# A change to a kernel

A Trainium2 kernel in raw Bass. Each change is traced through the code before it is run; then its result is given, and at the end why.

## The inputs

From the reference program:

~~~python
D_MODEL = 1024
BATCH = 1
SEQ = 256
DEPTH = 2
N_MIXERS = 2
HEAD_DIM = 64
FOX_HEADS = D_MODEL // HEAD_DIM
DIL_HEADS = D_MODEL // HEAD_DIM
DIL_CONFIGS = ((128, 1), (512, 4), (2048, 16))
N_DIL_GROUPS = len(DIL_CONFIGS)
ROPE_THETA = 500000.0
ROPE_DIM = HEAD_DIM // 4
D_FF = 2816
Q_BLOCK = 128
EPS = 1e-6
MACARON_WEIGHT = 0.5
N_SUBLAYERS = 3
N_FOX_LAYERS = (DEPTH + 1) // 2
N_DIL_LAYERS = DEPTH // 2
FOX_IN = 3 * FOX_HEADS * HEAD_DIM + FOX_HEADS
DIL_IN = N_DIL_GROUPS * 3 * DIL_HEADS * HEAD_DIM
D_MIX = D_MODEL
C_CONV = D_MIX // 4
NSA_HEADS = 4
C_NSA = NSA_HEADS * HEAD_DIM
C_SGU = D_MIX // 4
C_POOL = D_MIX // 4
CONV_K = 31
CMP_LEN = 32
CMP_STRIDE = 16
SEL_LEN = 64
SEL_TOPK = 16
WINDOW = 512
SGU_CHUNK = 128
SGU_GROUPS = 4
POOL_WINDOWS = (2, 4, 8, 16)
FFN_DIM = 2816
FFN_CONV_K = 3
ROPE_THETA_2 = 10000.0
RMS_EPS = 1e-6
LN_EPS = 1e-5
NEG_INF = -1e30
FORCE_SCORE = 1e6
N_IN = 2 * C_CONV + C_NSA + 6 * HEAD_DIM + 3 * NSA_HEADS + 2 * C_SGU + C_POOL
def setup_inputs(seed=0):
    out = dict(first_inputs(seed))
    for name, value in second_inputs(seed + 1).items():
        if name != "x":
            out[name + "_2"] = value
    return out
def setup_inputs(seed=0):
    import zlib
    import numpy as np
    out = dict(_drawn_inputs(seed))
    spreads = {}
    factors = {'mod_b': 3.858,
     'norm_g': 5.755,
     'fox_q_g': 8.0,
     'fox_k_g': 8.0,
     'dil_q_g': 8.0,
     'dil_k_g': 8.0,
     'conv_dw_b_2': 90.253,
     'conv_ln_b_2': 200.0,
     'nsa_pe_k_2': 64.0,
     'nsa_pe_v_2': 20.953,
     'sgu_ln_g_2': 24.744,
     'sgu_ln_b_2': 64.0,
     'norm_mix_pre_2': 5.233,
     'norm_mix_post_2': 6.956,
     'norm_ffn_pre_2': 4.793,
     'norm_ffn_post_2': 6.844,
     'conv_ln_g_2': 64.0,
     'nsa_ck_w1_2': 8.0,
     'nsa_ck_w2_2': 8.0,
     'nsa_cv_w1_2': 3.291,
     'sgu_b_2': 8.0,
     'pool_scale_2': 8.0,
     'ffn_conv_b_2': 8.0}
    for name, (base, spread) in spreads.items():
        noise = np.random.default_rng([zlib.crc32(name.encode()), seed]).standard_normal(out[name].shape)
        drawn = base * np.exp(spread * noise) if base else spread * noise
        out[name] = __import__('jax').numpy.asarray(drawn.astype(out[name].dtype))
    for name, factor in factors.items():
        out[name] = (out[name] * factor).astype(out[name].dtype)
    return out
~~~

## The kernel

This version passes the check below. Parts that the changes do not touch are left out, as marked.

~~~python
from contextlib import ExitStack
import numpy as np
import concourse.bass as bass
from concourse import mybir
F32 = mybir.dt.float32
F32R = mybir.dt.float32r
I32 = mybir.dt.int32
ALU = mybir.AluOpType
ACT = mybir.ActivationFunctionType
AX = mybir.AxisListType
P = 128
T = 256
NT = T // P
D = 1024
KC = D // P
# ... lines 16 to 18 left out
FF = 2816
UPS = FF // 256
FC = FF // P
STEP = 4096
HALF, QUARTER = STEP // 2, STEP // 4
SLOTS = 4
SPLITS = 4
LEAD = 3
TAIL = 3
RING = 2
UPQ, DOWNQ = 4 * UPS, FC
# ... lines 30 to 34 left out
MOD_FOX = MOD_UP * UPS + 14
MOD_FFN = MOD_FOX + 22
MOD_FFN2 = MOD_FFN + MOD_UP * UPS + 14
MOD_SPAN = {0: (0, MOD_FOX), 1: (MOD_FFN, MOD_FFN2), 2: (MOD_FFN2, MODS)}
# ... lines 39 to 50 left out
UNIT_AT = {u: n for n, u in enumerate(UNITS)}
# ... lines 52 to 60 left out
FAR = 1.0e30
ROUND = 1.5 * 2.0 ** 23
TWO_PI = (6.28125, 1.93500518798828125e-3, 3.0199159819e-7)
PHASES = [("ffn0", UPQ + DOWNQ), ("fox", 4 * 6), ("fox_out", 8), ("ffn1", UPQ + DOWNQ),
          ("ffn2", UPQ + DOWNQ), ("dil", 4 * 6 * GROUPS), ("dil_out", 8), ("ffn3", UPQ + DOWNQ),
          ("mix0", 16), ("mix0_out", 8), ("ffn4", UPQ + DOWNQ),
          ("mix1", 16), ("mix1_out", 8), ("ffn5", UPQ + DOWNQ)]
BASE, QUARTERS = {}, 0
for _name, _n in PHASES:
    BASE[_name] = QUARTERS
    QUARTERS += _n
HALVES = QUARTERS // 2
# ... lines 73 to 78 stand in the diff
QKT = {"kv": 0, "q": 1, "qr": 3, "keys": 5}
FOX_STEPS = (("qk", 0), ("qk", 1), ("v", 0), ("qk", 2), ("v", 1), ("qk", 3))
FOX_END = {(what, i): 4 * j + 3 for j, (what, i) in enumerate(FOX_STEPS)}
FOX_QK = {6: 0, 10: 1, 18: 2, 25: 3}
FOX_S = {10: 0, 12: 1, 14: 2, 16: 3, 20: 4, 22: 5, 26: 6, 27: 7}
FOX_T = {11: 0, 13: 1, 15: 2, 17: 3, 21: 4, 23: 5, 27: 6, 28: 7}
FOX_V = {12: 0, 14: 1, 16: 2, 18: 3, 22: 4, 24: 5, 28: 6, 29: 7}
FOX_O = {23: (0, 0, 2, 4), 24: (1, 2, 4, 5), 26: (2, 4, 6, 6), 29: (3, 6, 7, 6), 30: (4, 7, 8, 7)}
FOX_MOD = (0, 1, 2, 3, 5, 6, 7, 9, 10, 11, 12, 13, 14, 15, 17, 18, 19, 20, 21, 22, 24, 25)
PT_BANK = (6, 6, 6, 6, 6, 6, 6, 4)
OT_FOX = len(FOX_O)
DIL_AT = (768, 0)
# ... lines 91 to 93 left out
for _name, _n in [("mod_b", LAYERS * 72), ("norm_g", LAYERS * 24), ("mix_pre", LAYERS * 8), ("ffn_pre", LAYERS * 8),
                  ("conv_w", LAYERS * TAPS * 2), ("conv_b", LAYERS * 2), ("conv_g", LAYERS * 2), ("conv_lb", LAYERS * 2),
                  ("pool_s", LAYERS * 2), ("fc_w", LAYERS * 3 * 44), ("fc_b", LAYERS * 44), ("sgu_b", LAYERS * 4),
                  ("c", KC)]:
# ... lines 98 to 114 left out
class Tick:
    def __init__(self, eng, sem):
        self.eng, self.sem, self.n, self.it, self.per, self.start = eng, sem, 0, None, 0, 0
    def mark(self, ins):
        ins.then_inc(self.sem, 1)
        self.n += 1
    def settle(self, back=0):
        v = self.n - back
        self.eng.wait_ge(self.sem, v if self.it is None else self.it * self.per + v)
    def enter(self, it, per):
        self.it, self.per, self.start = it, per, self.n
    def leave(self, turns):
        assert self.n - self.start == self.per, (self.n - self.start, self.per)
        self.it, self.n = None, self.start + turns * self.per
def build(nc, a, out):
    ctx = ExitStack()
    with ctx:
        def sb(name, shape, dt=F32):
            return ctx.enter_context(nc.sbuf_tensor(name, shape, dt))
        def sem(name):
            return ctx.enter_context(nc.semaphore(name))
        ARENA = 23040
        WF = KC * HEADS
        sizes = [("ring", SLOTS * HALF), ("w_hi", SPLITS * QUARTER), ("hT", KC * T), ("h_hi", KC * T), ("arena", ARENA),
                 ("wf", WF), ("wf_hi", WF)]
        slab_at, slab_n = {}, 0
        for n_, w_ in sizes:
            slab_at[n_] = slab_n
            slab_n += w_
        sb("slab", [P, slab_n])
        slab_base = nc.sbuf_base - 4 * slab_n
        def over(name, at, shape, dt=F32):
            return nc.alloc_sbuf_tensor_at(name, shape, dt, offset=slab_base + 4 * at)
        ring = over("ring", slab_at["ring"], [P, SLOTS, HALF])
        ring_lo = over("ring_lo", slab_at["ring"], [P, SLOTS, HALF], F32R)
# ... lines 150 to 155 stand in the diff
        hid_lo = over("hid_lo", slab_at["arena"] + FC * T, [P, FC * T], F32R)
        hid_whole = over("hid_whole", slab_at["arena"] + FC * T, [P, FC * T])
        wf = over("wf", slab_at["wf"], [P, KC, HEADS])
        wf_lo = over("wf_lo", slab_at["wf"], [P, KC, HEADS], F32R)
        wf_hi = over("wf_hi", slab_at["wf_hi"], [P, KC, HEADS], F32R)
        x = sb("x", [P, NT, D])
        xn = sb("xn", [P, NT, D])
        gate = sb("gate", [P, 3, D])
        wa, wb, wc = sb("wa", [P, 1024]), sb("wb", [P, 1024]), sb("wc", [P, 1024])
        cols = sb("cols", [P, NCOLS])
        rows = sb("rows", [P, NROWS])
        konst = sb("konst", [P, NKONST])
        pos = sb("pos", [P, NT], I32)
        cact = sb("cact", [P, KC])
        modcol = sb("modcol", [P, 3, 2, KC])
# ... lines 171 to 179 left out
        ps = ctx.enter_context(nc.psum_tensor("ps", [P, 8, 512], F32))
# ... lines 181 to 189 left out
        mring = arena[:, A0 + 6 * D:A0 + 6 * D + MRING * QUARTER].rearrange("p (h n) -> p h n", h=MRING)
# ... lines 191 to 197 left out
        sel_r = over("sel_r", slab_at["arena"] + 7680, [HEADS, HEADS * P], F32R)[:, :]
        fox_pT = [arena[:, 9728 + i * FW:9728 + (i + 1) * FW] for i in range(2)]
        ncum_hi = over("ncum_hi", slab_at["arena"] + 10496, [HEADS, T], F32R)
        ncum_lo = over("ncum_lo", slab_at["arena"] + 10496 + T, [HEADS, T], F32R)
        DIL_W = GROUPS * (T + P)
        dil_bufs = dict(qT=arena[:, 0:6144], kT=arena[:, 6144:12288], v=arena[:, 12288:18432], s=arena[:, 18432:23040])
        dil_pT = [[arena[:, 18432 + 3 * DIL_W + g * FW:18432 + 3 * DIL_W + (g + 1) * FW] for g in range(GROUPS)],
                  [wa[:, 0:FW], wa[:, FW:2 * FW], wb[:, 0:FW]]]
        dil_oT = xn[:, :, :].rearrange("p t (c n) -> p (t c) n", n=T)
        mod_first = [arena[:, at:at + D] for at in [i * D for i in range(11)] + [A0 + i * D for i in range(2, 5)]] + [wa[:, :], wb[:, :]]
# ... lines 208 to 229 left out
        zg = wa[:, :].rearrange("p (t n) -> p t n", t=NT)
        vn = wb[:, 0:512].rearrange("p (t n) -> p t n", t=NT)
# ... lines 232 to 242 left out
        slot_full = [sem(f"slot_full{i}") for i in range(SLOTS)]
        w_hi_ready, w_lo_ready, w_lo_pool = sem("w_hi_ready"), sem("w_lo_ready"), sem("w_lo_pool")
        part_done = sem("part_done")
        quarter_done = sem("quarter_done")
        cols_in, x_in, konst_in, late_in, gate_in, mix_in = [sem(n) for n in ("cols_in", "x_in", "konst_in", "late_in", "gate_in", "mix_in")]
        first_in = [sem(f"first_in{i}") for i in range(4 * FIRST)]
        crow_in, crow_ready = sem("crow_in"), sem("crow_ready")
        mod_in = [sem(f"mod_in{i}") for i in range(MRING)]
        mod_used = sem("mod_used")
        col_ready = sem("col_ready")
        gate_sum, gate_ready = sem("gate_sum"), sem("gate_ready")
        cact_ready = sem("cact_ready")
# ... lines 255 to 260 stand in the diff
        f_sum, f_copied, f_T, f_abs, f_ln, lf_ready, cum_sum, cum_ready = [sem(n) for n in ("f_sum", "f_copied", "f_T", "f_abs", "f_ln", "lf_ready", "cum_sum", "cum_ready")]
        cum_hi, sel_ready = sem("cum_hi"), sem("sel_ready")
        sq_ready, ss_ready, rs_ready, qk_read, qn_ready, qk_T, qk_copied, v_copied = [sem(n) for n in ("sq_ready", "ss_ready", "rs_ready", "qk_read", "qn_ready", "qk_T", "qk_copied", "v_copied")]
        s_done, max_ready, exp_ready, p_T, pT_dve, pT_act, o_sum, o_ready = [
            sem(n) for n in ("s_done", "max_ready", "exp_ready", "p_T", "pT_dve", "pT_act", "o_sum", "o_ready")]
        o_T, oT_hi, oT_lo = sem("o_T"), sem("oT_hi"), sem("oT_lo")
        od_sum, od_kept, rl_ready, od_ready, od_hi, od_lo = [sem(n) for n in ("od_sum", "od_kept", "rl_ready", "od_ready", "od_hi", "od_lo")]
        hid_hi_ready, wf_hi_ready, wf_ready = sem("hid_hi_ready"), sem("wf_hi_ready"), sem("wf_ready")
        a_sig, a_gated, a_T, cv_ready, c_copied, d_copied, b_gelu = [sem(n) for n in ("a_sig", "a_gated", "a_T", "cv_ready", "c_copied", "d_copied", "b_gelu")]
        rot_ready, conv_ready, q_T, qkT_ready, blk_ready = [sem(n) for n in ("rot_ready", "conv_ready", "q_T", "qkT_ready", "blk_ready")]
        hid_sum, hid_ready, kv_sum, kv_ready = [sem(n) for n in ("hid_sum", "hid_ready", "kv_sum", "kv_ready")]
        pool_sum, pool_copied, pool_mix, pool_hi, pool_out = [sem(n) for n in ("pool_sum", "pool_copied", "pool_mix", "pool_hi", "pool_out")]
        vn_ready, sgu_sum, sgu_ready, sgu_T, sgu_hi, sgu_out = [sem(n) for n in ("vn_ready", "sgu_sum", "sgu_ready", "sgu_T", "sgu_hi", "sgu_out")]
        ns_done, nmax_ready, nexp_ready, nw_ready, np_ready, np_T, npT_copied, no_sum, no_hi, no_out = [
            sem(n) for n in ("ns_done", "nmax_ready", "nexp_ready", "nw_ready", "np_ready", "np_T", "npT_copied", "no_sum", "no_hi", "no_out")]
        mu_sum, cd_ready, csq_ready, var_sum, cn_ready, conv_hi, conv_out = [sem(n) for n in ("mu_sum", "cd_ready", "csq_ready", "var_sum", "cn_ready", "conv_hi", "conv_out")]
        yms_ready, zvar_ready, zstd_ready, cstd_ready = [sem(n) for n in ("yms_ready", "zvar_ready", "zstd_ready", "cstd_ready")]
        stored = sem("stored")
        block = ctx.enter_context(nc.Block())
        def val(it, c, per=RING):
            return c if it is None else it * per + c
# ... lines 282 to 284 left out
        TURNQ = 4 * RING
        PEEL, TURNS = UPS % RING, UPS // RING
        @block.sync
        def _(sp):
            for n in range(4 * FIRST):
                sp.dma_start(mod_first[n], a["mod"][n // 4, :, n % 4 * QUARTER:(n % 4 + 1) * QUARTER]).then_inc(first_in[n], 16)
            for h in range(SLOTS):
                sp.dma_start(ring[:, h, :], a["stream"][h, :, :]).then_inc(slot_full[h], 16)
            whole = HALVES // SLOTS
            with sp.Fori(1, whole) as i:
                for r in range(SLOTS):
                    sp.wait_ge(quarter_done, i * (2 * SLOTS) + 2 * (r - SLOTS + 1))
                    sp.dma_start(ring[:, r, :], a["stream"][i * SLOTS + r, :, :]).then_inc(slot_full[r], 16)
            for h in range(whole * SLOTS, HALVES):
                sp.wait_ge(quarter_done, 2 * (h - SLOTS + 1))
                sp.dma_start(ring[:, h % SLOTS, :], a["stream"][h, :, :]).then_inc(slot_full[h % SLOTS], 16)
# ... lines 301 to 305 left out
        def _(pool):
# ... lines 307 to 312 left out
            def split(f):
                q0 = BASE[f"ffn{f}"] + 5
                def step(j, it):
                    q = q0 + 4 * j
                    pool.wait_ge(w_hi_ready, val(it, q + 1, TURNQ))
                    slot, cs = (q // 2) % SLOTS, slice((q % 2) * QUARTER, (q % 2 + 1) * QUARTER)
                    nc.gpsimd.tensor_tensor(ring_lo[:, slot, cs], ring[:, slot, cs], w_hi[:, q % SPLITS, :], ALU.subtract).then_inc(w_lo_pool, 1)
# ... lines 320 to 324 left out
            def mod_load(q, r):
                pool.dma_start(mring[:, r, :], a["mod"][q, :, r * QUARTER:(r + 1) * QUARTER]).then_inc(mod_in[r], 16)
# ... lines 327 to 359 left out
        def _(pe):
            def low_part(q, it, per):
                before = sum(p < q for p in POOL_Q)
                mine = sum(q <= p < q + per for p in POOL_Q)
                if q in POOL_Q:
                    pe.wait_ge(w_lo_pool, val(it, before + 1, mine))
                else:
                    pe.wait_ge(w_lo_ready, val(it, q + 1 - before, per - mine))
            def quarter(q, it, per, lhs, out_of, first, last, ends=False):
                low_part(q, it, per)
                slot, half, buf = (q // 2) % SLOTS, (q % 2) * QUARTER, q % SPLITS
                order = [(i, tt) for tt in range(NT) for i in range(2)] if ends else [(i, tt) for i in range(2) for tt in range(NT)]
                for n, (i, tt) in enumerate(order):
                    hi = w_hi[:, buf, i * 512:(i + 1) * 512]
                    lo = ring_lo[:, slot, half + i * 512:half + (i + 1) * 512]
                    x_hi, x_lo = lhs(i, tt)
                    dst = out_of(i, tt)
                    nc.tensor.matmul(dst, x_lo, hi, start=first(i), stop=False)
                    nc.tensor.matmul(dst, x_hi, lo, start=False, stop=False)
                    mm = nc.tensor.matmul(dst, x_hi, hi, start=False, stop=last(i))
                    if ends and n in (1, 2):
                        mm.then_inc(part_done, 1)
                mm.then_inc(quarter_done, 1)
            def up(q, bank, it=None, per=0, fresh=None, after=None):
                for r in range(4):
                    def lhs(i, tt):
# ... lines 386 to 388 left out
                        return h_hi[:, 2 * r + i, ts], h_lo[:, 2 * r + i, ts]
                    quarter(q + r, it, per, lhs, lambda i, tt: ps[:, bank + tt, :],
# ... lines 391 to 393 left out
            def up_turned(q, bank, it, per, fresh):
                for r in range(4):
                    low_part(q + r, it, per)
                    slot, half, buf = ((q + r) // 2) % SLOTS, ((q + r) % 2) * QUARTER, (q + r) % SPLITS
                    for i in range(2):
                        if fresh is not None:
                            pe.wait_ge(fresh[0], fresh[1] + 2 * r + i + 1)
                        for b in range(4):
                            o = i * 512 + b * P
                            hi, lo = w_hi[:, buf, o:o + P], ring_lo[:, slot, half + o:half + o + P]
                            x_hi, x_lo = h_hi[:, 2 * r + i, :], h_lo[:, 2 * r + i, :]
                            dst = ps[:, bank + b // 2, (b % 2) * T:(b % 2 + 1) * T]
                            nc.tensor.matmul(dst, hi, x_lo, start=(r == 0 and i == 0 and b % 2 == 0), stop=False)
# ... lines 407 to 412 stand in the diff
                quarter(q + kk, None, 0, lhs, lambda i, tt: ps[:, bank + 2 * tt + i, :], lambda i: kk == 0, lambda i: kk == count - 1, kk == count - 1)
            def down_last(q, count, parts, bank, late=None):
                tail = range(count - TAIL, count)
                def three(kk, tt, i):
                    slot, half, buf = ((q + kk) // 2) % SLOTS, ((q + kk) % 2) * QUARTER, (q + kk) % SPLITS
                    x_hi, x_lo = parts(kk, tt)
                    hi = w_hi[:, buf, i * 512:(i + 1) * 512]
                    lo = ring_lo[:, slot, half + i * 512:half + (i + 1) * 512]
                    dst = ps[:, bank + 2 * tt + i, :]
                    nc.tensor.matmul(dst, x_lo, hi, start=False, stop=False)
                    nc.tensor.matmul(dst, x_hi, lo, start=False, stop=False)
                    return nc.tensor.matmul(dst, x_hi, hi, start=False, stop=(kk == count - 1))
                for kk in tail:
                    if late is not None and kk == late[0]:
                        pe.wait_ge(late[1], late[2])
                    low_part(q + kk, None, 0)
# ... lines 429 to 434 left out
                for kk in tail:
                    three(kk, 1, 1).then_inc(quarter_done, 1)
            def h_parts(kk, tt):
                return h_hi[:, kk, tt * P:(tt + 1) * P], h_lo[:, kk, tt * P:(tt + 1) * P]
# ... lines 439 to 441 left out
            def norm(m):
                def turn(c, tt):
                    b, o = norm_at(m, c)
                    return nc.tensor.transpose(ps[:, b, o + tt * P:o + (tt + 1) * P], xn[:, tt, c * P:(c + 1) * P], ident)
                for tt in range(NT):
                    for c in range(KC):
# ... lines 448 to 451 left out
                        mm = turn(c, tt)
                        if tt == 1:
                            mm.then_inc(norm_T, 1)
            def gates(layer, s, bank=6):
                pe.wait_ge(mod_used, UNIT_AT["gate", layer, s, 7] + 1)
                for half in range(2):
                        g = 6 * layer + 2 * s + half
                        if g >= 2:
                            pe.wait_ge(gate_ready, g - 1)
                        o = g % ACCS * 512
                        nc.tensor.matmul(ps[:, bank + half, :], ones, accs[:, o:o + 512], start=True, stop=True).then_inc(gate_sum, 1)
            def ffn(f, conv, m):
                q0 = BASE[f"ffn{f}"]
                v0 = UPS * (f - 4) if conv else UPS * f
# ... lines 466 to 471 stand in the diff
                    step(j, None)
                with pe.Fori(ahead, TURNS) as it:
                    for r in range(RING):
                        step(PEEL + r, it)
                pe.wait_ge(fconv_ready if conv else h_ready, v0 + UPS - 1)
                for kk in range(DOWNQ):
# ... lines 478 to 483 stand in the diff
                down_last(q0 + UPQ, DOWNQ, hid_parts, DOWN_BANK)
            def qkv(q0, z0, w0, groups, m):
                def turn_qk(z, it):
                    pe.wait_ge(qn_ready, val(it, z + 1, 4))
                    pe.wait_ge(qk_copied, val(it, z, 4))
                    for pr in range(4):
                        for tt in range(NT):
                            o = (pr % 2) * T + tt * P
                            mm = nc.tensor.transpose(ps[:, 6 + pr // 2, o:o + P], wb[:, tt * 512 + pr * P:tt * 512 + (pr + 1) * P], ident)
                    mm.then_inc(qk_T, 1)
                def group(it):
                    for j in range(6):
                        if j >= 2:
                            pe.wait_ge(qk_read, val(it, z0 + j - 1, 4))
                        else:
                            pe.wait_ge(v_copied, val(it, w0 + j - 1, 2))
# ... lines 500 to 504 left out
            def fox():
                def logits():
                    pe.wait_ge(norm_lo, 8 * 2)
                    pe.wait_ge(wf_ready, 1)
                    for k in range(KC):
                        out = ps[0:HEADS, 4, 0:T]
                        nc.tensor.matmul(out, wf_lo[:, k, :], h_hi[:, k, :], start=(k == 0), stop=False)
                        nc.tensor.matmul(out, wf_hi[:, k, :], h_lo[:, k, :], start=False, stop=False)
                        mm = nc.tensor.matmul(out, wf_hi[:, k, :], h_hi[:, k, :], start=False, stop=(k == KC - 1))
# ... lines 514 to 524 left out
                def turn_qk(z):
# ... lines 526 to 532 left out
                    for w in range(2):
                        for pr in range(2):
                            for tt in range(NT):
                                o, i = pr * T + tt * P, tt * 512 + w * 256 + pr * P
                                mm = nc.tensor.transpose(ps[:, (6 if z < 2 else 4) + w, o:o + P], wb[:, i:i + P], ident)
# ... lines 538 to 879 left out
        def _(act):
            tick = Tick(act, act_tick)
            def split(first, end, it=None, per=0):
                for q in range(first, min(end, QUARTERS)):
                    half = q // 2
                    if q % 2 == 0 or q == first:
                        act.wait_ge(slot_full[half % SLOTS], val(it, 16 * (half // SLOTS + 1), 16 * (per // (2 * SLOTS))))
                    if q >= SPLITS:
                        act.wait_ge(quarter_done, val(it, q - SPLITS + 1, per))
                    nc.scalar.activation(w_hi[:, q % SPLITS, :], ring[:, half % SLOTS, (q % 2) * QUARTER:(q % 2 + 1) * QUARTER],
                                         ACT.Copy).then_inc(w_hi_ready, 1)
            def split_step(q, it=None, per=0):
                split(q + LEAD, q + LEAD + 4, it, per)
# ... lines 893 to 910 left out
            def norm_parts(m):
# ... lines 912 to 915 left out
                for c in range(KC):
# ... lines 917 to 920 left out
                    if m < 6:
                        ins = nc.scalar.activation(h_hi[:, c, :], ps[:, b, o:o + T], ACT.Identity, bias=modcol[:, m % 3, 0, c:c + 1],
                                                   scale=modcol[:, m % 3, 1, c:c + 1])
                    else:
                        g = (COLS["mix_pre"] if m % 2 == 0 else COLS["ffn_pre"]) + 8 * ((m - 6) // 2) + c
                        ins = nc.scalar.activation(h_hi[:, c, :], ps[:, b, o:o + T], ACT.Copy, scale=cols[:, g:g + 1])
# ... lines 927 to 931 left out
            def down_split(f):
                q0 = BASE[f"ffn{f}"] + UPQ
                turned = q0 + DOWNQ // 2 - 1 + SPLITS
                split(q0 + LEAD, turned)
                keep_hi(f, UPS - 1, None)
# ... lines 937 to 939 left out
                    nc.scalar.activation(rope[:, :, :, :].rearrange("p w t n -> p (w t n)"),
                                         rtmp[:, 0:2, :].rearrange("p w n -> p (w n)"), ACT.Sin).then_inc(rope_ready, 1)
                    turned += 6
                split(turned, q0 + DOWNQ + LEAD - 2)
            def keep_hi(f, j, it):
                act.wait_ge(h_ready, val(it, UPS * f + j + 1))
                o, half = val(it, j * 512, RING * 512), (j % 2) * 512
                nc.scalar.activation(hid_hi[:, bass.ds(o, 512)], wb[:, half:half + 512], ACT.Copy).then_inc(hid_hi_ready, 1)
            def ffn(f):
                q0 = BASE[f"ffn{f}"]
                def step(j, it):
                    u, b = UPS * f + j, UP_BANKS[j % 2]
# ... lines 952 to 960 stand in the diff
                    for r in range(RING):
                        step(PEEL + r, it)
                down_split(f)
            def ffn_conv(f):
                q0, v0 = BASE[f"ffn{f}"], UPS * (f - 4)
                def gelu(j, it):
                    v = v0 + j
                    act.wait_ge(fgate_ready, val(it, v + 1))
                    nc.scalar.activation(wc[:, 0:512], wb[:, 0:512], ACT.Gelu_apprx_tanh).then_inc(gelu_ready, 1)
                def step(j, it):
                    q = q0 + 4 * j + 4
                    split(q, q + 2, it, TURNQ)
                    if j > 0:
                        gelu(j - 1, it)
                    split(q + 2, q + 4, it, TURNQ)
# ... lines 976 to 981 left out
                gelu(UPS - 1, None)
                split(q0 + UPQ + 4, q0 + UPQ + DOWNQ + LEAD - 2)
            def qkv(q0, z0, w0, bufs, groups):
                def group(it):
                    def at(c, per):
                        return c if it is None else it * per + c
                    def copy_qk(z, j):
                        act.wait_ge(qk_T, at(z + 1, 4))
                        buf = bufs["qT"] if j < 2 else bufs["kT"]
                        o = at((j % 2) * 1024, PAIRS * T)
                        nc.scalar.activation(buf[:, bass.ds(o, 1024)], psf[:, 6 * 512:8 * 512], ACT.Copy).then_inc(qk_copied, 1)
                    for j in range(6):
                        split_step(q0 + 4 * j, it, 24)
                        act.wait_ge(quarter_done, at(q0 + 4 * j + 4, 24))
                        b = UP_BANKS[j % 2]
                        if j < 4:
                            act.wait_ge(qk_read, at(z0 + j, 4))
                            nc.scalar.activation(wa[:, :], psf[:, b * 512:(b + 2) * 512], ACT.Square, scale=HD ** -0.5).then_inc(sq_ready, 1)
                            act.wait_ge(ss_ready, at(z0 + j + 1, 4))
                            nc.scalar.activation(rs16[:, :], ss16[:, :], ACT.Sqrt, bias=eps_col).then_inc(rs_ready, 1)
                        else:
                            for tt in range(NT):
                                o = at(tt * D + (j - 4) * 512, 2048)
                                ins = nc.scalar.activation(bufs["v"][:, bass.ds(o, 512)], ps[:, b + tt, :], ACT.Copy)
# ... lines 1006 to 1010 left out
            def fox():
                def squares(z):
                    b = UP_BANKS[FOX_STEPS.index(("qk", z)) % 2]
                    act.wait_ge(quarter_done, BASE["fox"] + FOX_END["qk", z] + 1)
                    act.wait_ge(qk_T, z)
                    nc.scalar.activation(wb[:, :], psf[:, b * 512:(b + 2) * 512], ACT.Copy).then_inc(qk_read, 1)
                    act.wait_ge(qk_read, z + 1)
                    nc.scalar.activation(wa[:, :], wb[:, :], ACT.Square, scale=HD ** -0.5).then_inc(sq_ready, 1)
# ... lines 1019 to 1021 left out
                def keep_v(i):
                    b = UP_BANKS[FOX_STEPS.index(("v", i)) % 2]
                    act.wait_ge(quarter_done, BASE["fox"] + FOX_END["v", i] + 1)
                    for tt in range(NT):
                        o = tt * D + i * 512
                        ins = nc.scalar.activation(fox_v[:, o:o + 512], ps[:, b + tt, :], ACT.Copy)
                    ins.then_inc(v_copied, 1)
                def keep_qk(z):
# ... lines 1030 to 1032 left out
                    nc.scalar.activation(fox_qT[:, o], ps[:, b, :], ACT.Copy, scale=HD ** -0.5)
                    nc.scalar.activation(fox_kT[:, o], ps[:, b + 1, :], ACT.Copy).then_inc(qk_copied, 1)
# ... lines 1035 to 1044 left out
                def keep_out(i, c0, c1, bank):
                    act.wait_ge(o_T, i + 1)
                    nc.scalar.activation(h_hi[:, c0:c1, :].rearrange("p c t -> p (c t)"), ps[:, bank, 0:(c1 - c0) * T], ACT.Copy).then_inc(oT_hi, 1)
                for n in range(33):
# ... lines 1049 to 1056 left out
                    if n == 8:
                        act.wait_ge(late_in, 16)
                        nc.scalar.activation(sel_r, sel, ACT.Copy).then_inc(sel_ready, 1)
# ... lines 1060 to 1071 left out
            def attention(G, a_0, bufs):
# ... lines 1073 to 1075 left out
                for h in range(HEADS + 3):
                    if h >= 4 and h % 2 == 0:
                        p = h // 2 - 2
                        act.wait_ge(od_ready, p + 1)
                        nc.scalar.activation(h_hi[:, p, :], dil_oT[:, p, :], ACT.Copy).then_inc(od_hi, 1)
# ... lines 1081 to 1088 left out
                    if 1 <= h <= HEADS:
# ... lines 1090 to 1092 left out
                        nc.scalar.activation(dil_pT[(h - 1) % 2][2], psf[:, DIL_PT + 1024:DIL_PT + 1024 + FW], ACT.Copy).then_inc(pT_act, 1)
                    if h >= 3 and h % 2 == 1:
                        p = (h - 3) // 2
                        act.wait_ge(od_sum, p + 1)
                        nc.scalar.activation(dil_oT[:, p, :], psf[:, DIL_O[p % 2]:DIL_O[p % 2] + T], ACT.Copy).then_inc(od_kept, 1)
            def attention_out(k, name):
                split(BASE[name] + 4, BASE[name] + 8 + LEAD - 2)
            def mixer(l):
# ... lines 1101 to 1122 left out
                act.wait_ge(quarter_done, q0 + 4)
                nc.scalar.activation(wb[:, 0:512].rearrange("p (t n) -> p t n", t=NT), ps[:, bA:bA + 2, C2:2 * C2], ACT.Sigmoid).then_inc(a_sig, 1)
                split(q0 + 7, q0 + 9)
                act.wait_ge(a_T, l + 1)
                nc.scalar.activation(cv[:, :, TAPS - 1:CVW], ps[:, 6, :].rearrange("p (c t) -> p c t", c=2), ACT.Copy).then_inc(cv_ready, 1)
                split(q0 + 9, q0 + 11)
                act.wait_ge(quarter_done, q0 + 8)
                nc.scalar.activation(cq[:, :, 0:C2], ps[:, bC:bC + 2, 0:C2], ACT.Copy, scale=HD ** -0.5)
                nc.scalar.activation(cq[:, :, C2:512], ps[:, bC:bC + 2, C2:512], ACT.Copy).then_inc(c_copied, 1)
                split(q0 + 11, q0 + 12)
                act.wait_ge(q_T, 2 * l + 1)
                nc.scalar.activation(qkT[:, 0:3 * T], psf[:, bA * 512:bA * 512 + 3 * T], ACT.Copy).then_inc(qkT_ready, 1)
                split(q0 + 12, q0 + 14)
                act.wait_ge(q_T, 2 * l + 2)
                nc.scalar.activation(qkT[:, 3 * T:7 * T], psf[:, bC * 512:bC * 512 + 4 * T], ACT.Copy).then_inc(qkT_ready, 1)
                split(q0 + 14, q0 + 15)
                act.wait_ge(quarter_done, q0 + 12)
                nc.scalar.activation(gt[:, :, :], ps[:, bD:bD + 2, 384:396], ACT.Sigmoid)
                nc.scalar.activation(dv[:, :, :], ps[:, bD:bD + 2, 0:384], ACT.Copy).then_inc(d_copied, 1)
# ... lines 1142 to 1148 left out
                nc.scalar.activation(pT, ps[:, 7, :], ACT.Copy).then_inc(pool_copied, 1)
# ... lines 1150 to 1152 left out
                act.wait_ge(quarter_done, q0 + 16)
# ... lines 1154 to 1170 left out
                nc.scalar.activation(h_hi[:, 4:6, :].rearrange("p c t -> p (c t)"), ps[:, 6, :], ACT.Copy).then_inc(sgu_hi, 1)
# ... lines 1172 to 1175 left out
                nc.scalar.activation(h_hi[:, 2:4, :].rearrange("p c t -> p (c t)"), ps[:, 7, :], ACT.Copy).then_inc(no_hi, 1)
                act.wait_ge(var_sum, l + 1)
                nc.scalar.activation(wb[:, 0:T], ps[:, 6, T:2 * T], ACT.Sqrt, bias=ln_eps_col).then_inc(cstd_ready, 1)
# ... lines 1179 to 1184 left out
                nc.scalar.activation(h_hi[:, 0:2, :], hT[:, 0:2, :], ACT.Copy).then_inc(conv_hi, 1)
                split(q0 + 23, q0 + 24 + LEAD - 2)
            def post_norm(end, k, bank):
# ... lines 1188 to 1198 left out
                act.wait_ge(quarter_done, end)
# ... lines 1200 to 1207 left out
            nc.scalar.activation(crow, crow, ACT.Silu).then_inc(crow_ready, 1)
            act.wait_ge(cols_in, 16)
            nc.scalar.activation(cact[:, :], cols[:, COLS["c"]:COLS["c"] + KC], ACT.Silu).then_inc(cact_ready, 1)
# ... lines 1211 to 1213 left out
            nc.scalar.activation(wf_hi[:, :, :], wf[:, :, :], ACT.Copy).then_inc(wf_hi_ready, 1)
# ... lines 1215 to 1244 left out
        def _(dve):
# ... lines 1246 to 1249 left out
            def split(first, end, it=None, per=0):
                for q in range(first, min(end, QUARTERS)):
                    if q in POOL_Q:
                        continue
                    dve.wait_ge(w_hi_ready, val(it, q + 1, per))
                    slot, cs = (q // 2) % SLOTS, slice((q % 2) * QUARTER, (q % 2 + 1) * QUARTER)
                    v.tensor_tensor(ring_lo[:, slot, cs], ring[:, slot, cs], w_hi[:, q % SPLITS, :], ALU.subtract).then_inc(w_lo_ready, 1)
            def split_step(q, it=None, per=0):
                split(q + LEAD, q + LEAD + 4, it, per)
            def norm(m):
                for tt in range(NT):
# ... lines 1261 to 1263 left out
                    for half in (slice(0, 512), slice(512, D)):
                        v.tensor_scalar(xn[:, tt, half], x[:, tt, half], rstd[:, tt:tt + 1], None, ALU.mult).then_inc(xn_ready, 1)
# ... lines 1266 to 1291 left out
            def mod_gate(t, layer, s, i):
                half, r = i // 4, i % 4
# ... lines 1294 to 1317 left out
            def mod_turn(t, it, n):
# ... lines 1319 to 1321 left out
                dve.wait_ge(mod_in[t % 4], val(it, t // 4 * 16 + 16, 16))
                dve.wait_ge(mod_used, val(it, t - 1, 4))
# ... lines 1324 to 1326 left out
                if n == 3:
                    dve.wait_ge(mod_used, val(it, t + 1, 4))
                    tick.mark(v.tensor_copy(modraw[:, bass.ds(val(it, at - 3, 4), 4)], modfew))
# ... lines 1330 to 1334 left out
            def mod_cols(layer, s):
# ... lines 1336 to 1341 left out
                tick.mark(v.tensor_tensor(modcol[:, s, :, :].rearrange("p w c -> p (w c)"), raw, cols[:, b:b + 16], ALU.add))
                tick.settle()
                v.scalar_tensor_tensor(out=modcol[:, s, 1, :], in0=modcol[:, s, 1, :], scalar=1.0, in1=cols[:, g:g + 8],
                                       op0=ALU.add, op1=ALU.mult).then_inc(col_ready, 1)
                dve.wait_ge(col_ready, k)
            def gates(layer, s, bank=6):
                for half in range(2):
                        dve.wait_ge(gate_sum, 6 * layer + 2 * s + half + 1)
                        g = gate[:, s, half * 512:(half + 1) * 512]
                        v.tensor_tensor(g, ps[:, bank + half, :], g, ALU.add).then_inc(gate_ready, 1)
            def update(u, end, s, weight, bank):
                w = (wa, wb)
                for tt, lo, hi in ((0, 0, D), (1, 0, 512), (1, 512, D)):
                    if hi == 512:
# ... lines 1356 to 1358 left out
                    else:
                        dve.wait_ge(quarter_done, end)
                    o = (bank + 2 * tt) * 512
                    tick.mark(v.scalar_tensor_tensor(out=w[tt][:, lo:hi], in0=psf[:, o + lo:o + hi], scalar=weight, in1=gate[:, s, lo:hi],
                                                     op0=ALU.mult, op1=ALU.mult))
                    tick.settle()
                    v.tensor_tensor(x[:, tt, lo:hi], x[:, tt, lo:hi], w[tt][:, lo:hi], ALU.add).then_inc(x_half if hi == 512 else x_ready, 1)
            def update_normed(k, s, bank):
                w = (wa, wb)
                for tt in range(NT):
# ... lines 1369 to 1371 left out
                    for lo, hi in ((0, D),) if tt == 0 else ((0, 512), (512, D)):
                        tick.settle()
                        tick.mark(v.scalar_tensor_tensor(out=w[tt][:, lo:hi], in0=psf[:, o + lo:o + hi], scalar=rstd[:, 2 + tt:3 + tt],
                                                         in1=gate[:, s, lo:hi], op0=ALU.mult, op1=ALU.mult))
                        tick.settle()
                        v.tensor_tensor(x[:, tt, lo:hi], x[:, tt, lo:hi], w[tt][:, lo:hi], ALU.add).then_inc(x_half if hi == 512 else x_ready, 1)
            def ffn(f):
                q0 = BASE[f"ffn{f}"]
                mod = f in MOD_SPAN
                peel, turn = PEEL, RING
                t0, t1 = MOD_SPAN[f] if mod else (0, 0)
                def keep(j, it):
                    dve.wait_ge(hid_hi_ready, val(it, UPS * f + j + 1, turn))
                    o, half = val(it, j * 512, turn * 512), (j % 2) * 512
                    v.tensor_tensor(hid_lo[:, bass.ds(o, 512)], wb[:, half:half + 512], hid_hi[:, bass.ds(o, 512)], ALU.subtract).then_inc(hid_ready_all, 1)
                def step(j, it):
                    u, b = UPS * f + j, UP_BANKS[j % 2]
                    for r in range(4):
                        split(q0 + 4 * j + LEAD + r, q0 + 4 * j + LEAD + r + 1, it, 4 * turn)
                        if mod and r % 2 == 1:
                            t = t0 + MOD_UP * j + r // 2
                            if it is None:
# ... lines 1394 to 1408 stand in the diff
                d0 = q0 + UPQ
                turned = d0 + DOWNQ // 2 - 1 + SPLITS
                if mod:
                    mod_cols(*((0, 1), (1, 0), (1, 1))[f])
                rest = list(range(t0 + MOD_UP * UPS, t1)) if mod else []
                for q in range(d0 + LEAD, d0 + DOWNQ + LEAD - 2):
                    if q == turned:
                        keep(UPS - 1, None)
                        if f == 2:
                            angles(0)
                    if f == 2 and q == turned + 3:
                        angles(1)
# ... lines 1421 to 1432 left out
            def ffn_conv(f):
                q0, v0, l = BASE[f"ffn{f}"], UPS * (f - 4), f - 4
                acc = wb[:, :].rearrange("p (c t) -> p c t", c=4)
                def conv(j, it, pair):
                    b = UP_BANKS[j % 2]
                    dve.wait_ge(quarter_done, val(it, q0 + 4 * j + 4, TURNQ))
                    def src(c, lag):
                        return ps[:, b + c // 2, (c % 2) * T:(c % 2) * T + T - lag]
                    for c in pair:
# ... lines 1442 to 1444 left out
                        tick.mark(v.tensor_scalar(acc[:, c, :], src(c, 0), w, bias, ALU.mult, ALU.add))
                    for lag in (1, 2):
                        for c in pair:
# ... lines 1448 to 1450 left out
                            ins = v.scalar_tensor_tensor(out=acc[:, c, lag:T], in0=src(c, lag), scalar=w, in1=acc[:, c, lag:T],
                                                         op0=ALU.mult, op1=ALU.add)
# ... lines 1453 to 1460 left out
                def join(j, it):
                    y = v0 + j
                    dve.wait_ge(gelu_ready, val(it, y + 1))
                    dve.wait_ge(fconv_ready, val(it, y + 1))
                    o = bass.ds(val(it, j * 512, RING * 512), 512)
                    tick.mark(v.tensor_tensor(hid_whole[:, o], wc[:, 0:512], wb[:, 512:1024], ALU.mult))
                    tick.mark(v.tensor_tensor(hid_hi[:, o], wc[:, 0:512], wb[:, 512:1024], ALU.mult))
                    tick.settle()
                    v.tensor_tensor(hid_lo[:, o], hid_whole[:, o], hid_hi[:, o], ALU.subtract).then_inc(hid_ready_all, 1)
                def step(j, it):
                    q = q0 + 4 * j + 4
                    split(q, q + 1, it, TURNQ)
                    if j > 0:
                        conv(j - 1, it, (0, 1))
                    split(q + 1, q + 2, it, TURNQ)
                    if j > 0:
                        conv(j - 1, it, (2, 3))
                    split(q + 2, q + 3, it, TURNQ)
# ... lines 1479 to 1521 left out
            def forget_logit():
# ... lines 1523 to 1527 left out
                v.scalar_tensor_tensor(out=flog[:, 1, :], in0=flog[:, 0, :], scalar=-1.0, in1=flog[:, 0, :], op0=ALU.mult, op1=ALU.max).then_inc(f_abs, 1)
# ... lines 1529 to 1539 left out
            def qk(q0, z0, groups):
                def group(it):
                    def at(c, per):
                        return c if it is None else it * per + c
                    for j in range(4):
# ... lines 1545 to 1549 left out
                        v.tensor_reduce(ss16[:, :], wa[:, :].rearrange("p (h d) -> p h d", d=HD), AX.X, ALU.add).then_inc(ss_ready, 1)
# ... lines 1551 to 1554 left out
                        v.tensor_tensor(qn, heads, rs16[:, :].unsqueeze(2).broadcast_to([P, 16, HD]), ALU.mult).then_inc(qk_read, 1)
# ... lines 1556 to 1569 left out
                        v.tensor_tensor(x2, t[2], t[3], ALU.add).then_inc(qn_ready, 1)
# ... lines 1571 to 1577 left out
            def fox():
                def sums(z):
                    dve.wait_ge(sq_ready, z + 1)
                    v.tensor_reduce(ss16[:, :], wa[:, :].rearrange("p (h d) -> p h d", d=HD), AX.X, ALU.add).then_inc(ss_ready, 1)
# ... lines 1582 to 1612 left out
                def keep_out(i, c0, c1, bank):
                    dve.wait_ge(oT_hi, i + 1)
                    v.tensor_tensor(h_lo[:, c0:c1, :].rearrange("p c t -> p (c t)"), ps[:, bank, 0:(c1 - c0) * T],
                                    h_hi[:, c0:c1, :].rearrange("p c t -> p (c t)"), ALU.subtract).then_inc(oT_lo, 1)
                def out_heads(p):
                    for e in range(2):
# ... lines 1619 to 1623 left out
                        v.tensor_scalar(xn[:, 0, h * HD:(h + 1) * HD], ps[:, PT_BANK[p] + e, FW:FW + HD], rsum[:, e, 1:2], None, ALU.mult).then_inc(o_ready, 1)
# ... lines 1625 to 1657 left out
            def attention(G, a_0, bufs, masks):
# ... lines 1659 to 1664 left out
                def weighed(p):
                    o = DIL_O[p % 2]
                    dve.wait_ge(od_kept, p + 1)
                    v.tensor_tensor(dil_oT[:, p, :], dil_oT[:, p, :], psf[:, o + T:o + 2 * T], ALU.mult).then_inc(od_ready, 1)
                def low(p):
                    dve.wait_ge(od_hi, p + 1)
                    v.tensor_tensor(h_lo[:, p, :], dil_oT[:, p, :], h_hi[:, p, :], ALU.subtract).then_inc(od_lo, 1)
# ... lines 1672 to 1699 left out
            def mixer(l):
# ... lines 1701 to 1720 left out
                def weigh(h):
# ... lines 1722 to 1725 left out
                    v.tensor_tensor(rsum[:, h % 2, 0:6], rsum[:, h % 2, 0:6], g6[:, h, :], ALU.mult).then_inc(nw_ready, 1)
# ... lines 1727 to 1748 left out
                v.tensor_tensor(ac, ps[:, bA:bA + 2, 0:C2], wb[:, 0:512].rearrange("p (t n) -> p t n", t=NT), ALU.mult).then_inc(a_gated, 1)
# ... lines 1750 to 1824 left out
                v.tensor_tensor(vn, vn, ln[1], ALU.add).then_inc(vn_ready, 1)
# ... lines 1826 to 1841 left out
                v.tensor_tensor(flat(h_lo, 4), ps[:, 6, :], flat(h_hi, 4), ALU.subtract).then_inc(sgu_out, 1)
# ... lines 1843 to 1848 left out
                v.tensor_tensor(flat(h_lo, 2), ps[:, 7, :], flat(h_hi, 2), ALU.subtract).then_inc(no_out, 1)
# ... lines 1850 to 1853 left out
                v.tensor_tensor(cd, cd, wb[:, 0:T].unsqueeze(1).broadcast_to([P, 2, T]), ALU.mult).then_inc(cn_ready, 1)
                split(q0 + 22, q0 + 23)
                dve.wait_ge(conv_hi, l + 1)
                v.tensor_tensor(flat(h_lo, 0), flat(hT, 0), flat(h_hi, 0), ALU.subtract).then_inc(conv_out, 1)
# ... lines 1858 to 2028 left out
~~~

## The check

Each version is built for the chip and then run in the instruction-level simulator with its race detector on. The run must end, and the outputs must be finite and agree with the reference within bounds. A version can fail by a data race, a semaphore race, a deadlock, NaN or inf, wrong values, a read of memory that it has not written, or a refusal by the build. The simulator fills memory that was never written with NaN and refuses most reads of bytes that still belong to an earlier tile.

## Change 1, to the kernel above

~~~diff
--- before.py
+++ after.py
@@ -73,6 +73,7 @@
 NORM_AT = [BASE[n] for n, _ in PHASES if not n.endswith("_out")]
 POOL_Q = [BASE[_f] + 4 * _j + 5 for _f in ("ffn4", "ffn5") for _j in range(UPS)]
 UP_BANKS = (0, 2)
+WIDE_BANKS = ((6, 7, 0, 1), (2, 3, 4, 5))
 MIX_BANKS = (0, 2, 4, 0)
 DOWN_BANK = 2
 MIX_CHUNKS = (6, 7, 4, 5, 2, 3, 0, 1)
@@ -150,6 +151,7 @@
         w_hi = over("w_hi", slab_at["w_hi"], [P, SPLITS, QUARTER], F32R)
         hT = over("hT", slab_at["hT"], [P, KC, T])
         h_lo = over("h_lo", slab_at["hT"], [P, KC, T], F32R)
+        h_both = over("h_both", slab_at["hT"], [P, 2, KC, T], F32R)
         h_hi = over("h_hi", slab_at["h_hi"], [P, KC, T], F32R)
         arena = over("arena", slab_at["arena"], [P, ARENA])
         hid_hi = over("hid_hi", slab_at["arena"], [P, FC * T], F32R)
@@ -255,6 +257,7 @@
         dve_tick, act_tick = sem("dve_tick"), sem("act_tick")
         x_ready, x_half = sem("x_ready"), sem("x_half")
         ms_ready, xn_ready, norm_T, norm_hi, norm_lo = sem("ms_ready"), sem("xn_ready"), sem("norm_T"), sem("norm_hi"), sem("norm_lo")
+        low_kept, gate_whole = sem("low_kept"), sem("gate_whole")
         silu_ready, h_ready, hid_ready_all = sem("silu_ready"), sem("h_ready"), sem("hid_ready_all")
         fgate_ready, fconv_ready, gelu_ready = sem("fgate_ready"), sem("fconv_ready"), sem("gelu_ready")
         ang_ready, rope_ready = sem("ang_ready"), sem("rope_ready")
@@ -407,6 +410,18 @@
                             nc.tensor.matmul(dst, hi, x_hi, start=False, stop=False)
                             mm = nc.tensor.matmul(dst, lo, x_hi, start=False, stop=(r == 3 and i == 1 and b % 2 == 1))
                     mm.then_inc(quarter_done, 1)
+            def up_wide(q, banks, it, per):
+                for r in range(4):
+                    low_part(q + r, it, per)
+                    slot, half, buf = ((q + r) // 2) % SLOTS, ((q + r) % 2) * QUARTER, (q + r) % SPLITS
+                    for i in range(2):
+                        for b in range(4):
+                            o = i * 512 + b * P
+                            hi, lo = w_hi[:, buf, o:o + P], ring_lo[:, slot, half + o:half + o + P]
+                            nc.tensor.matmul(ps[:, banks[b], :].rearrange("p (w t) -> p w t", w=2), hi, h_both[:, :, 2 * r + i, :],
+                                             start=(r == 0 and i == 0), stop=False)
+                            mm = nc.tensor.matmul(ps[:, banks[b], T:2 * T], lo, h_hi[:, 2 * r + i, :], start=False, stop=(r == 3 and i == 1))
+                    mm.then_inc(quarter_done, 1)
             def down(q, kk, count, parts, bank):
                 def lhs(i, tt):
                     return parts(kk, tt)
@@ -466,6 +481,9 @@
                 def step(j, it):
                     if v0 + j >= RING or it is not None:
                         pe.wait_ge(fconv_ready if conv else h_ready, val(it, v0 + j - RING + 1))
+                    if f < 4 and j > 0:
+                        up_wide(q0 + 4 * j, WIDE_BANKS[j % 2], it, TURNQ)
+                        return
                     up_turned(q0 + 4 * j, UP_BANKS[j % 2], it, TURNQ, (norm_lo, 8 * m) if j == 0 else None)
                 ahead = 1 if v0 == 0 else 0
                 for j in range(PEEL + ahead * RING):
@@ -478,6 +496,7 @@
                     if kk % 2 == 0:
                         pe.wait_ge(hid_ready_all, UPS * f + kk // 2 + 1)
                     if f < 3 and kk in GATES[f]:
+                        pe.wait_ge(h_ready, UPS * (f + 1))
                         gates(*GATES[f][kk])
                     if kk < DOWNQ - TAIL:
                         down(q0 + UPQ, kk, DOWNQ, hid_parts, DOWN_BANK)
@@ -952,9 +971,15 @@
                     split_step(q0 + 4 * j, it, TURNQ)
                     act.wait_ge(quarter_done, val(it, q0 + 4 * j + 4, TURNQ))
                     act.wait_ge(h_ready, val(it, u))
-                    nc.scalar.activation(wa[:, 0:512], ps[:, b, :], ACT.Silu).then_inc(silu_ready, 1)
-                    if j > 0:
-                        keep_hi(f, j - 1, it)
+                    if j == 0:
+                        nc.scalar.activation(wa[:, 0:512], ps[:, b, :], ACT.Silu).then_inc(silu_ready, 1)
+                        return
+                    for n, b in enumerate(WIDE_BANKS[j % 2][::2]):
+                        low = ps[:, b:b + 2, 0:T]
+                        nc.scalar.activation(wa[:, n * 512:(n + 1) * 512].rearrange("p (b t) -> p b t", b=2), low, ACT.Copy).then_inc(low_kept, 1)
+                    keep_hi(f, j - 1, it)
+                    act.wait_ge(gate_whole, val(it, (UPS - 1) * f + j))
+                    nc.scalar.activation(wa[:, 0:512], wa[:, 0:512], ACT.Silu).then_inc(silu_ready, 1)
                 for j in range(PEEL):
                     step(j, None)
                 with act.Fori(0, TURNS) as it:
@@ -1394,15 +1419,27 @@
                                 mod_nth(t)
                             else:
                                 mod_turn(t, it, MOD_UP * (j - peel) + r // 2)
+                    half = (j % 2) * 512
+                    if j == 0:
+                        dve.wait_ge(silu_ready, u + 1)
+                        v.tensor_tensor(wb[:, half:half + 512], ps[:, b + 1, :], wa[:, 0:512], ALU.mult).then_inc(h_ready, 1)
+                        return
+                    for n, b in enumerate(WIDE_BANKS[j % 2][::2]):
+                        dve.wait_ge(low_kept, val(it, 2 * ((UPS - 1) * f + j - 1) + n + 1, 2 * turn))
+                        low = wa[:, n * 512:(n + 1) * 512].rearrange("p (b t) -> p b t", b=2)
+                        ins = v.tensor_tensor(low, ps[:, b:b + 2, T:2 * T], low, ALU.add)
+                        if n == 0:
+                            ins.then_inc(gate_whole, 1)
+                        else:
+                            tick.mark(ins)
+                    keep(j - 1, it)
                     dve.wait_ge(silu_ready, val(it, u + 1, turn))
-                    half = (j % 2) * 512
-                    v.tensor_tensor(wb[:, half:half + 512], ps[:, b + 1, :], wa[:, 0:512], ALU.mult).then_inc(h_ready, 1)
-                    if j > 0:
-                        keep(j - 1, it)
+                    tick.settle()
+                    v.tensor_tensor(wb[:, half:half + 512], wa[:, 512:1024], wa[:, 0:512], ALU.mult).then_inc(h_ready, 1)
                 for j in range(peel):
                     step(j, None)
                 with dve.Fori(0, UPS // turn) as it:
-                    tick.enter(it, 1 if mod else 0)
+                    tick.enter(it, (1 if mod else 0) + turn)
                     for r in range(turn):
                         step(peel + r, it)
                 tick.leave(UPS // turn)
~~~

### Trace

1. The hunks in order.
 - `WIDE_BANKS` adds bank sets (6,7,0,1) and (2,3,4,5).
 - `h_both` is an F32R view [P,2,KC,T] at `hT`.
 - Two semaphores are added: `low_kept` and `gate_whole`.
 - `up_wide` is a new PE routine: a 512-column matmul and a 256-column one per block.
 - PE `step` uses `up_wide` when f < 4 and j > 0.
 - A wait on `h_ready` goes before PE `gates` (banks 6 and 7).
 - ACT `step` copies the low halves to `wa[:, 0:1024]`, moves `keep_hi`, waits on `gate_whole` and runs Silu in place.
 - DVE `step` adds the halves, moves `keep` and multiplies from `wa`. `tick.enter` gets `+ turn`.

2. Does `h_both` cover the right bytes? `sizes` places "hT" (2048 elements) directly before "h_hi" (2048). So w=0 is `h_lo` and w=1 is `h_hi`. The slice `h_both[:, :, 2 * r + i, :]` is [P,2,256] with step 2048, so 512 moving columns, and the output `ps[:, banks[b], :]` is 512 fp32, one whole bank. Both fit the limits. The bytes are written through `h_lo` and `h_hi`, which are also F32R, by DVE and ACT. No write is made under the name `h_both`. The Trainium skill does not say that a rounded operand must be written under its own name, so this stays a residual risk. As to order, j=0 runs `up_turned` with `fresh = (norm_lo, 8*m)`, which waits up to 8m+8. Every h_lo chunk is therefore complete before the first wide matmul at j=1.

3. Is the arithmetic right? Columns 0:T collect hi·x_lo. Columns T:2T collect hi·x_hi plus lo·x_hi. Their sum is the same three products as in `up_turned`. `start=(r == 0 and i == 0)` is set once per bank, on the full-width matmul, and each b has its own bank. The skill's PSUM page says that such a flag clears bits over the whole bank; here no second group shares it, so nothing is lost. Blocks b=0,1 are the gate, as in `bank + b // 2`, and b=2,3 the value. `WIDE_BANKS[j % 2][::2]` gives (6,0) or (2,4), so n=0 is the gate and n=1 the value. The layout [b,t] in `wa` matches the former (b%2)*T layout.

4. PE overwriting banks still being read. UPS = 11, PEEL = 1, TURNS = 5.
 - f=0, j=0: banks 0,1.
 - j=1: banks 2..5. With v0+j = 1 there is no wait, and none is needed against j=0. Norm readers of any bank finished before `norm_lo` reached its full count.
 - j=2: banks 6,7,0,1; the wait is h_ready ≥ 1, so j=0 has been read.
 - j=3, it=1, r=0: step(1, it) gives a wait of 2·1 + 0 + 1 − 2 + 1 = 2, so j=1 has finished with banks 2..5.
 - j=10, it=4, r=1: 8 + 2 − 1 = 9, so j=8 is done with 6,7,0,1.
 DVE increments `h_ready` only after both adds. The second add is settled, and `silu_ready` implies the first. ACT's copies come before those adds. All readers are covered.

5. The down phase uses `DOWN_BANK` 2, banks 2..5. Its wait is h_ready ≥ v0+10, which means that j=9, the last user of 2..5, is finished. The tail j=10 sits in 6,7,0,1 and is disjoint. Does `gates` then collide on 6 and 7? The new wait `UPS * (f + 1)` is satisfied by the product of j=10. That product needs quarters through q0+43, all issued before down, and DVE/ACT splits up to q0+46, whose ACT waits reach quarter_done q0+43. So the wait cannot close a cycle.

6. Do ACT and DVE share a bank at one moment? At j=2 ACT copies 6,7 and marks `low_kept`, then copies 0,1. DVE waits for the first count and reads 6,7; it waits for the second before reading 0,1. The engines are on different banks, or ordered. The next wide ACT read waits `h_ready ≥ u`, so j's DVE reads are over.

7. Counts of `low_kept`: each ffn gives 20. At f=0, j=1, the waits are 1 and 2; at j=2 they are 3 and 4, with 4 per turn. At f=3, j=10 (it=4, j=2 in code): 16 + 2·(30+1) + 2 = 80, and four ffns give 80. `gate_whole`: one per wide step, wait 2·it + 10f + j. For f=1, it=0, j=1 it is 11, the first after ten. Both semaphores have one incrementing engine each.

8. `wa` reuse. ACT's copy into both halves waits for `h_ready ≥ u`, so the product of j−1 has read `wa[:, 512:1024]` and `wa[:, 0:512]`. Silu in place waits for `gate_whole`, which is attached to the n=0 add. The product needs `silu_ready` and `tick.settle()` for the n=1 add; that settles the same-engine read after write, which the DVE page warns about. At ffn0 `mod_first` includes `wa[:, :]`, but its lower half was already overwritten at j=0, so that data has been consumed by then. Lines 1294 to 1326 are left out, so mod scratch cannot be read.

9. Could the moved `keep` calls hang? ACT: copy, copy, `keep_hi(j-1)` (wait h_ready ≥ u, already met), wait gate_whole, Silu. DVE: add, add, `keep(j-1)` waiting on `hid_hi_ready`, wait silu, product. ACT's keep depends only on the earlier product; DVE's first add depends only on the first copy. No cycle appears. The `wb` half for j was last read by `keep_hi(j-2)` and `keep(j-2)`; the latter issued during step j−1, ahead of its product, whose `h_ready` ACT has since awaited. The hid range is unchanged.

10. `Tick` bookkeeping. In a loop turn there are two wide steps, each marking once at n=1. `mod_turn` marks at n == 3 only, and its n runs 0..3. Total 3 = 1 + 2 with mod; 2 for f=3. The assertion in `leave` holds, and `it * per + v` uses the same per. The j=0 peel returns before the mark at n=1. Left-out lines could use `settle(back=...)`, which is unseen.

11. Operand rules. The DVE adds take one PSUM input and one SBUF input; the product takes two SBUF inputs both at partition 0. ACT reads PSUM [P,2,256] across two banks and writes SBUF fp32. Two more semaphores come on top of about 150.

12. Phase boundaries. Ffn3's j=2 writes banks 6,7 after dil; j=0 needed `norm_lo` of ffn3's norm, which follows the update. After an ffn, the next norm follows the update of x, which follows down. For f ≥ 4, `ffn_conv` and `up_turned` keep their old banks, as `f < 4` decides on PE.

13. Weighing: no fault was found. The riskiest new access is PE writing banks 6,7,0,1 at j=2 and later, and again in `gates`; it is closed by the `h_ready` waits of v0+j−RING+1 and `UPS * (f + 1)`. What remains is the unwritten name `h_both` and the unseen mod lines. The forecast is a pass.

Verdict before the run: it passes the check (chance of passing: 85 in 100).

### Result

The version read memory that it had not written, or went out of bounds.

~~~text
RuntimeError: Attempt to read data for sbuf tensor h_both_54 (id: 12) accessed memory that's potentially conflicting with
  - h_lo_53 (line 148, 
~~~

## Trying a fix

Step 2 left this open only as a risk. The message, cut after `h_lo_53 (line 148, `, refuses a read through `h_both_54` (id 12) of bytes held by `h_lo_53`; line 148 is the allocation in `over`. DVE writes the low chunks as `h_lo` and ACT the high ones as `h_hi`; at j=1 `up_wide` reads both through `h_both`, the new allocation that nothing writes. Waiting on `norm_lo` orders the events but does not change the owner. A repair has to give writers and readers one allocation. Turning both old names into views of `h_both` mends every printed use, the high half included; writing only through `h_both` would break the `h_lo` and `h_hi` readers.

~~~diff
--- before.py
+++ after.py
@@ -151,7 +151,6 @@
         w_hi = over("w_hi", slab_at["w_hi"], [P, SPLITS, QUARTER], F32R)
         hT = over("hT", slab_at["hT"], [P, KC, T])
-        h_lo = over("h_lo", slab_at["hT"], [P, KC, T], F32R)
         h_both = over("h_both", slab_at["hT"], [P, 2, KC, T], F32R)
-        h_hi = over("h_hi", slab_at["h_hi"], [P, KC, T], F32R)
+        h_lo, h_hi = h_both[:, 0, :, :], h_both[:, 1, :, :]
         arena = over("arena", slab_at["arena"], [P, ARENA])
         hid_hi = over("hid_hi", slab_at["arena"], [P, FC * T], F32R)
~~~

`hT` and `h_hi` are adjacent slabs of 2048 elements, so both views keep their bytes, shape and dtype, while writes and wide reads now share one owner. Indexing a view again already works for `dil_oT` and `mring`. The risks are a left-out use that needs a tensor handle, an ownership check coarser than bytes where `hT` is still written separately, and a later fault in the wide steps. The counts found in the trace favour a pass. Chance of passing: 82 in 100.

The patched version passed the check.

The patched version passes the check, so sharing one tensor suffices; it was not run on a chip. Addresses, instructions and waits stay as they were, and only the ownership that the simulator tracks is settled: the patch quiets the check and gives up no overlap and no part of the change. That DVE writes the low chunks of the ffn norms rests on left-out lines.

## Why change 1 failed

The rule that decides the case is read from the check's text, the message and the accesses of the passing kernel: bytes belong to the tensor through which they were last written, and most reads through another tensor are refused, as this one is. Before the change the matmuls read `h_lo` and `h_hi` under the names used to write them. By the Trainium skill's SBUF page an operand is a start address with step and count pairs, with no tensor name in it, so only the checker objects.

The trace in hindsight. Step 2 came to the place and passed on. It wrote "No write is made under the name `h_both`", then treated this as a question of F32R rounding and left it a "residual risk"; step 13 repeated it and forecast a pass. It took equal addresses for equal ownership, although the check's own text says that the simulator "refuses most reads of bytes that still belong to an earlier tile".

The printed kernel shows the pattern to compare with. `ring_lo` is written by the `ALU.subtract` and read as `ring_lo`. `hid_whole` is written and read as `hid_whole` before `hid_lo` is written over it. In `mixer`, `hT` feeds the subtraction that writes `h_lo`, and the matmuls read `h_lo`. For `h_both` the change adds a read and no write under its name; in the patched version the writes go through its slices.

The recounted waits hold: 1, 2 and 9 for the banks, 80 for `low_kept`, 11 for `gate_whole`. In step 10, "n runs 0..3" rests on `MOD_UP` being 2, which the step did not state. Step 8 inferred from the overwritten lower half of `wa` that all of the `mod_first` data there had been consumed; the printed lines do not show this for the upper half.

To carry over. When a change adds another tensor over bytes that existing tensors name, check that every byte read through the new tensor was last written through that tensor or a view of it; if another tensor wrote it last, this simulator refuses most such reads even where address and order are right.
